# A change to a kernel

A Trainium2 kernel in Tile for eight cores. Each change is traced through the code before it is run; then its result is given, and at the end why.

## The inputs

From the reference program:

~~~python
D_MODEL = 2048
BATCH = 1
SEQ = 256
DEPTH = 1
CHUNK = 64
Q_BLOCK = 128
FOX_HEADS = 8
FOX_HEAD_DIM = 128
DIFF_HEADS = 8
DIFF_QK_DIM = 64
DIFF_HEAD_DIM = 2 * DIFF_QK_DIM
ROPE_DIM = DIFF_QK_DIM // 4
ROPE_THETA = 500000.0
D_FF = 5504
CONV_WIDTH = 3
EPS = 1e-6
NEG_INF = -1e30
FOX_W = FOX_HEADS * FOX_HEAD_DIM
DIFF_W = DIFF_HEADS * DIFF_HEAD_DIM
MIX_W = FOX_W + DIFF_W
IN_COLS = 3 * FOX_W + FOX_HEADS + 3 * DIFF_W
kernel_name = "hybrid_fox_diffattn_convffn"
_drawn_inputs = setup_float32
def setup_float32(seed: int = 0) -> dict:
    key = jax.random.key(0)
    ks = jax.random.split(key, 20)
    f32 = jnp.float32
    nrm = lambda k, shape, s: jax.random.normal(k, shape, f32) * s
    gain = lambda k, shape: 1.0 + 0.02 * jax.random.normal(k, shape, f32)
    return {
        "x": jax.random.normal(ks[0], (BATCH, SEQ, D_MODEL), f32),
        "norm1_g": gain(ks[1], (DEPTH, D_MODEL)),
        "w_in": nrm(ks[2], (DEPTH, D_MODEL, IN_COLS), D_MODEL ** -0.5),
        "b_forget": 3.0 + 0.5 * jax.random.normal(ks[3], (DEPTH, FOX_HEADS), f32),
        "fox_q_g": gain(ks[4], (DEPTH, FOX_HEAD_DIM)),
        "fox_k_g": gain(ks[5], (DEPTH, FOX_HEAD_DIM)),
        "diff_q_g": gain(ks[6], (DEPTH, DIFF_QK_DIM)),
        "diff_k_g": gain(ks[7], (DEPTH, DIFF_QK_DIM)),
        "lam_q1": nrm(ks[8], (DEPTH, DIFF_QK_DIM), 0.1),
        "lam_k1": nrm(ks[9], (DEPTH, DIFF_QK_DIM), 0.1),
        "lam_q2": nrm(ks[10], (DEPTH, DIFF_QK_DIM), 0.1),
        "lam_k2": nrm(ks[11], (DEPTH, DIFF_QK_DIM), 0.1),
        "diff_subln_g": gain(ks[12], (DEPTH, DIFF_HEAD_DIM)),
        "w_out": nrm(ks[13], (DEPTH, MIX_W, D_MODEL), MIX_W ** -0.5),
        "norm2_g": gain(ks[14], (DEPTH, D_MODEL)),
        "w_up": nrm(ks[15], (DEPTH, D_MODEL, 2 * D_FF), D_MODEL ** -0.5),
        "conv_w": nrm(ks[16], (DEPTH, CONV_WIDTH, 2 * D_FF), CONV_WIDTH ** -0.5),
        "conv_b": nrm(ks[17], (DEPTH, 2 * D_FF), 0.02),
        "w_down": nrm(ks[18], (DEPTH, D_FF, D_MODEL), D_FF ** -0.5),
    }
def setup_float32(seed=0):
    import zlib
    import numpy as np
    out = dict(_drawn_inputs(seed))
    spreads = {}
    factors = {'norm1_g': 2.754,
     'fox_q_g': 8.0,
     'fox_k_g': 8.0,
     'diff_q_g': 4.749,
     'diff_k_g': 5.14,
     'lam_k1': 8.0,
     'lam_q2': 8.0,
     'diff_subln_g': 5.8,
     'norm2_g': 4.179,
     'conv_b': 4.385}
    for name, (base, spread) in spreads.items():
        noise = np.random.default_rng([zlib.crc32(name.encode()), seed]).standard_normal(out[name].shape)
        drawn = base * np.exp(spread * noise) if base else spread * noise
        out[name] = __import__('jax').numpy.asarray(drawn.astype(out[name].dtype))
    for name, factor in factors.items():
        out[name] = (out[name] * factor).astype(out[name].dtype)
    return out
def setup_inputs():
    return {k: jnp.asarray(v).astype(jnp.bfloat16) for k, v in setup_float32(0).items()}
~~~

## The kernel

This version passes the check below.

~~~python
import numpy as np
import ml_dtypes
import concourse.bass as bass
from concourse import mybir
F32 = mybir.dt.float32
BF = mybir.dt.bfloat16
HF = mybir.dt.float16
ALU = mybir.AluOpType
ACTF = mybir.ActivationFunctionType
AX = mybir.AxisListType
ET = mybir.EngineType
GROUP = [list(range(8))]
EPS = 1e-6
S8 = ("core_a", "core_b", "hbm")
def input_shard_spec():
    return {
        "w_out": (None, None, S8),
        "w_down": (None, None, S8),
        "norm2_g": (None, S8),
    }
NF = 48
def _tables():
    cf = np.zeros((2, 128, NF), np.float32)
    cb = np.zeros((2, 128, 256), np.float32)
    p = np.arange(128)
    inv = 500000.0 ** (-np.arange(0, 16, 2, dtype=np.float32) / np.float32(16))
    for t in range(2):
        fox = 1.0 if t == 0 else 0.0
        nm = np.zeros(128) if t == 0 else ((p % 64) < 16).astype(np.float32)
        cf[t, :, 0] = fox
        cf[t, :, 1] = 1 - fox
        cf[t, :, 2] = fox * 128 ** -0.5
        cf[t, :, 3] = (1 - fox) * 64 ** -0.5
        cf[t, :, 4] = 1.0 if t == 0 else (p < 64)
        cf[t, :, 5] = 0.0 if t == 0 else (p >= 64)
        cf[t, :, 6] = (1 / 128 if t == 0 else 1 / 64) ** 0.5
        cf[t, :, 7] = EPS
        cf[t, :, 8] = nm
        cf[t, :, 9] = 1 - nm
        cf[t, :, 10] = -0.5 * (1 - fox)
        cf[t, :, 11] = 1.0
        for b in range(2):
            ang = (p + 128 * b).astype(np.float32)[:, None] * inv[None, :]
            cf[t, :, 16 + 16 * b : 24 + 16 * b] = np.cos(ang) if t else 1.0
            cf[t, :, 24 + 16 * b : 32 + 16 * b] = np.sin(ang) if t else 0.0
        cf[t, :, 12] = -fox
        ok = (p[None, :] <= p[:, None]) if t == 0 else ((p[None, :] // 64) <= (p[:, None] // 64))
        m = np.where(ok, 0.0, -1e30)
        cb[t, :, 0:128] = m
        cb[t, :, 128:256] = -fox * (p[:, None] <= p[None, :])
    return cf, cb.astype(ml_dtypes.bfloat16), np.eye(128, dtype=ml_dtypes.bfloat16), np.eye(128, dtype=np.float16)
def _pb(ap, n):
    return ap[0:1, :].broadcast_to([128, n])
def kernel(tc, ins, outs):
    nc = tc.nc
    V, A, P, T, SP = nc.vector, nc.scalar, nc.gpsimd, nc.tensor, nc.sync
    x, w_in, w_out = ins["x"], ins["w_in"], ins["w_out"]
    w_up, w_down, out = ins["w_up"], ins["w_down"], outs[0]
    cf_np, cb_np, id_np, idh_np = _tables()
    cf_d = nc.inline_tensor(cf_np, name="cfconst")
    cb_d = nc.inline_tensor(cb_np, name="cbconst")
    id_d = nc.inline_tensor(id_np, name="idconst")
    idh_d = nc.inline_tensor(idh_np, name="idhconst")
    def rsq(dst, src, eps, scale=-0.5):
        A.activation(dst, src, ACTF.Ln, bias=eps)
        return A.activation(dst, dst, ACTF.Exp, scale=scale)
    def sync_after(inst, prev):
        tc.add_manual_dep(inst, prev.name, mybir.DependencyInfo(mybir.DependencyClass.Sync, mybir.DependencyReason.DATA), reason="pace")
    with tc.sbuf_pool(name="sb", bufs=1) as sb, tc.tile_pool(name="ps", bufs=2, space=bass.MemoryType.PSUM) as ps:
        def st(shape, dt, name):
            return sb.tile(shape, dt, name=name)
        def pst(shape, dt, tag):
            return ps.tile(shape, dt, tag=tag, name="ps" + tag, bufs={"v": 1, "x": 1}.get(tag, 2))
        pid = SP.partition_id()
        ty = pid // 4
        jj = pid % 4
        ident = st([128, 128], BF, "ident")
        identh = st([128, 128], HF, "identh")
        g1r = st([16, 128], BF, "g1r")
        g2r = st([2, 128], BF, "g2r")
        A.dma_start(out=ident[:], in_=id_d[:, :])
        A.dma_start(out=g1r[:], in_=ins["norm1_g"][0, :].rearrange("(k p) -> k p", p=128))
        xs = sb.tile([128, 2, 2048], BF, name="xs", tag="xs")
        wq = sb.tile([128, 16, 512], BF, name="wq", tag="wq")
        wv = st([128, 16, 256], BF, "wv")
        wz = st([128, 16, 2], BF, "wz")
        cf = st([128, NF], F32, "cf")
        cb = st([128, 256], BF, "cb")
        qoff = ty * 3080 + jj * 256
        def wsl(k0, kn, off, n):
            return w_in[0, k0 * 128 : (k0 + kn) * 128, bass.ds(off, n)].rearrange("(k p) c -> p k c", p=128)
        def ldw(k0, kn, j):
            dst = wq[:, k0 : k0 + kn, 256 * j : 256 * j + 256] if j < 2 else wv[:, k0 : k0 + kn, :]
            SP.dma_start(out=dst, in_=wsl(k0, kn, qoff + 1024 * j, 256))
        SP.dma_start(out=xs[:, 0, 0:1024], in_=x[0, 0:128, 0:1024])
        SP.dma_start(out=xs[:, 0, 1024:2048], in_=x[0, 0:128, 1024:2048])
        for c in range(4):
            ldw(4 * c, 4, 0)
            ldw(4 * c, 4, 1)
            if c == 1:
                SP.dma_start(out=cf[:], in_=cf_d[bass.ds(ty, 1), :, :].rearrange("a p f -> (a p) f"))
        SP.dma_start(out=wz[:], in_=wsl(0, 16, jj * 2 + 3072, 2))
        bfr = st([128, 2], BF, "bfr")
        SP.dma_start(out=bfr[:], in_=_pb(ins["b_forget"][:, bass.ds(jj * 2, 2)], 2))
        for c in range(2):
            SP.dma_start(out=xs[:, 1, 1024 * c : 1024 * c + 1024], in_=x[0, 128:256, 1024 * c : 1024 * c + 1024])
        SP.dma_start(out=identh[:], in_=idh_d[:, :])
        ldw(0, 8, 2)
        SP.dma_start(out=cb[:], in_=cb_d[bass.ds(ty, 1), :, :].rearrange("a p f -> (a p) f"))
        ldw(8, 8, 2)
        prow = st([1, 640], BF, "prow")
        def ldrow(lst):
            for nm, o, n in lst:
                P.dma_start(out=prow[:, o : o + n], in_=ins[nm][0:1, :])
        ldrow([("fox_q_g", 0, 128), ("fox_k_g", 128, 128), ("diff_q_g", 256, 64), ("diff_k_g", 320, 64)])
        ldrow([("lam_q1", 384, 64), ("lam_k1", 448, 64), ("lam_q2", 512, 64), ("lam_k2", 576, 64)])
        subr = st([128, 1], BF, "subr")
        P.dma_start(out=subr[:], in_=ins["diff_subln_g"][0, :].rearrange("(p o) -> p o", o=1))
        P.dma_start(out=g2r[:], in_=ins["norm2_g"][0, :].rearrange("(k p) -> k p", p=128))
        xo = st([128, 2, 256], BF, "xo")
        SP.dma_start(out=xo[:], in_=x[0, :, bass.ds(pid * 256, 256)].rearrange("(b p) c -> p b c", p=128))
        wo = st([128, 16, 256], BF, "wo")
        pace = []
        def paced(out_, in_, depth=3):
            i = SP.dma_start(out=out_, in_=in_)
            if len(pace) >= depth:
                sync_after(_ins(i), _ins(pace[-depth]))
            pace.append(i)
        for c in range(4):
            paced(wo[:, 4 * c : 4 * c + 4], w_out[0, 512 * c : 512 * c + 512, :].rearrange("(k p) c -> p k c", p=128))
        wu = st([128, 16, 1376], BF, "wu")
        goff = pid * 688
        cvr = st([11, 4, 128], BF, "cvr")
        V.memset(cvr[:], 0.0)
        def ldu(c0, c1):
            for g in range(2):
                for c in range(4):
                    paced(wu[:, 4 * c : 4 * c + 4, 688 * g + c0 : 688 * g + c1],
                          w_up[0, 512 * c : 512 * c + 512, bass.ds(goff + 5504 * g + c0, c1 - c0)].rearrange("(k p) c -> p k c", p=128))
        ldu(0, 256)
        for g in range(2):
            o = goff + 5504 * g
            SP.dma_start(out=cvr[5 * g : 5 * g + 5, 0:3, :], in_=ins["conv_w"][0, :, bass.ds(o, 640)].rearrange("j (i p) -> i j p", p=128))
            SP.dma_start(out=cvr[5 * g : 5 * g + 5, 3, :], in_=ins["conv_b"][0, bass.ds(o, 640)].rearrange("(i p) -> i p", p=128))
            SP.dma_start(out=cvr[10:11, 0:3, 64 * g : 64 * g + 48], in_=ins["conv_w"][0:1, :, bass.ds(o + 640, 48)])
            SP.dma_start(out=cvr[10:11, 3, 64 * g : 64 * g + 48], in_=ins["conv_b"][0:1, bass.ds(o + 640, 48)])
        ldu(256, 512)
        ldu(512, 688)
        wd = st([128, 8, 6, 256], BF, "wd")
        for r in range(8):
            paced(wd[:, r, 0:5], w_down[0, r * 688 : r * 688 + 640, :].rearrange("(k p) c -> p k c", p=128))
        paced(wd[0:48, :, 5, :], w_down[0].rearrange("(r q) c -> q r c", q=688)[640:688])
        A.preload_act_table_set("natural_log_exp_and_others")
        fl, dl, ffs, dds, m0, m1, ssc, epc, nmc, omc, mhd, one, nfx = (cf[:, i : i + 1] for i in range(13))
        onesb = st([128, 128], BF, "onesb")
        V.memset(onesb[:], 1.0)
        onef = st([1, 1], F32, "onef")
        V.memset(onef[:], 1.0)
        def warm(n):
            w = pst([128, 512], F32, "v")
            for _ in range(n):
                T.matmul(w[:, 0:256], wrm[:, 0:128], wrm[:], start=True, stop=True)
        gt = st([128, 18], F32, "gt")
        wrm = st([128, 256], BF, "wrm")
        V.memset(wrm[:], 0.0)
        junk = st([128, 2048], BF, "junk")
        ssp = st([128, 2, 4], F32, "ssp")
        ssx = st([128, 2], F32, "ssx")
        r1 = st([128, 2], F32, "r1")
        epr = st([128, 2], F32, "epr")
        epe = st([128, 1], F32, "epe")
        V.memset(epe[:], EPS)
        cco = st([128, 2], F32, "cco")
        V.memset(cco[:], 1.0)
        xT = st([128, 16, 256], HF, "xT")
        G = st([128, 2, 128], F32, "G")
        gcol = st([128, 4], F32, "gcol")
        CC = st([128, 2, 2, 16], HF, "CC")
        SS = st([128, 2, 2, 16], HF, "SS")
        Gr = st([128, 2, 16], F32, "Gr")
        gsub = st([128, 1], F32, "gsub")
        U = st([128, 128], F32, "U")
        kT = st([128, 2, 256], HF, "kT")
        vS = st([128, 2, 256], HF, "vS")
        lf = st([128, 2, 2], F32, "lf")
        Ms = [[st([128, 8, 128], HF, f"M{b}{h}") for h in range(2)] for b in range(2)]
        Xs = [[st([128, 8, 128], HF, f"X{b}{h}") for h in range(2)] for b in range(2)]
        x1 = [st([128, 2, 128], HF, f"x1{b}") for b in range(2)]
        R2 = [st([128, 128], F32, f"R2{b}") for b in range(2)]
        vb = st([128, 6, 2, 258], BF, "vb")
        cvf = st([128, 4, 11], F32, "cvf")
        wl = st([128, 16, 112], BF, "wl")
        act = [[st([128, 2, 128], BF, f"act{b}{g}") for g in range(3)] for b in range(2)]
        ATw = sb.tile([128, 4, 8, 2, 128], BF, name="ATw", tag="wq")
        ATx = [st([128, 8, 2, 128], BF, f"ATx{g}") for g in range(2)]
        AT = [[ATw[:, g] for g in range(3)], [ATw[:, 3], ATx[0][:], ATx[1][:]]]
        fs = [st([128, 256], BF, f"fs{b}") for b in range(2)]
        fax = sb.tile([128, 2, 2048], BF, name="fax", tag="xs")
        P.memset(vb[:, :, :, 0:2], 0.0)
        P.memset(wl[:, :, 48:64], 0.0)
        for b in range(2):
            P.memset(act[b][2][:], 0.0)
        xpt = {}
        def xpose(b, c):
            xpt[b, c] = pst([128, 4, 128], BF, "s" if b and c < 2 else "t")
            for k in range(4):
                T.transpose(xpt[b, c][:, k], xs[:, b, (4 * c + k) * 128 : (4 * c + k + 1) * 128], ident[:])
        def xcopy(b, p, eng):
            src = xpt[b, p // 2][:, 2 * (p % 2) : 2 * (p % 2) + 2]
            ts = slice(b * 128, b * 128 + 128)
            if eng == "V":
                V.tensor_tensor(xT[:, 2 * p : 2 * p + 2, ts], src, gt[:, 2 * p : 2 * p + 2].unsqueeze(2).broadcast_to([128, 2, 128]), ALU.mult)
            else:
                for k in range(2):
                    A.activation(xT[:, 2 * p + k, ts], src[:, k], ACTF.Copy, scale=gt[:, 2 * p + k : 2 * p + k + 1])
        def ssq(b, c, n):
            w = 2048 // n
            A.activation(junk[:, c * w : (c + 1) * w], xs[:, b, c * w : (c + 1) * w], ACTF.Square, scale=2048 ** -0.5, accum_out=ssp[:, b, c : c + 1])
        def ssqfin(b, n):
            V.tensor_reduce(ssx[:, b : b + 1], ssp[:, b, 0:n], AX.X, ALU.add)
            rsq(r1[:, b : b + 1], ssx[:, b : b + 1], epe[:])
            V.tensor_scalar(epr[:, b : b + 1], ssx[:, b : b + 1], EPS, EPS, ALU.add, ALU.mult)
        qks = [pst([128, 512], F32, "a") for _ in range(2)]
        def qkp(b, k0, k1):
            for k in range(k0, k1):
                T.matmul(qks[b][:], xT[:, k, b * 128 : (b + 1) * 128], wq[:, k], start=(k == 0), stop=(k == 15))
        def gains():
            pg = pst([128, 384], F32, "s")
            T.matmul(pg[:], onesb[0:1, :], prow[:, 0:384], start=True, stop=True)
            for j in range(2):
                s_f, s_d = (ffs, dds) if j == 0 else (fl, dl)
                V.tensor_scalar(G[:, j].rearrange("p (a b) -> p a b", a=2), pg[:, 256 + 64 * j : 320 + 64 * j].unsqueeze(1).broadcast_to([128, 2, 64]), s_d, None, ALU.mult)
                V.scalar_tensor_tensor(G[:, j], pg[:, 128 * j : 128 * j + 128], s_f, G[:, j], ALU.mult, ALU.add)
            V.tensor_scalar(Gr[:], G[:, :, 0:16], dl, fl, ALU.mult, ALU.add)
            for b in range(2):
                cs = cf[:, 16 + 16 * b : 24 + 16 * b].unsqueeze(1).broadcast_to([128, 2, 8])
                sn = cf[:, 24 + 16 * b : 32 + 16 * b].unsqueeze(1).broadcast_to([128, 2, 8])
                for hh in range(2):
                    P.tensor_tensor(CC[:, b, :, 8 * hh : 8 * hh + 8], Gr[:, :, 8 * hh : 8 * hh + 8], cs, ALU.mult)
                    P.tensor_tensor(SS[:, b, :, 8 * hh : 8 * hh + 8], Gr[:, :, 8 * hh : 8 * hh + 8], sn, ALU.mult)
            P.tensor_copy(out=U[:], in_=cb[:, 128:256])
            P.tensor_scalar(gsub[:], subr[:], 0.8, dl, ALU.mult, ALU.mult)
            P.tensor_scalar(gsub[:], gsub[:], fl, None, ALU.add)
        def gains_col():
            pt = pst([128, 2], F32, "s")
            for j in range(2):
                T.matmul(pt[:, j : j + 1], G[0:1, j], onef[:], start=(j == 0), stop=True, skip_group_check=True)
            V.tensor_scalar(gcol[:, 0:2], pt[:], omc, nmc, ALU.mult, ALU.add)
            V.tensor_scalar(gcol[:, 2:3], gcol[:, 0:1], m0, None, ALU.mult)
            V.tensor_scalar(gcol[:, 3:4], gcol[:, 0:1], m1, None, ALU.mult)
        ls = st([128, 4], F32, "ls")
        lp = st([128, 2, 64], F32, "lp")
        nl = st([128, 1], F32, "nl")
        def lam_a():
            pl = pst([128, 4, 64], F32, "x")
            T.matmul(pl[:], onesb[0:1, :], prow[:, 384:640].rearrange("p (a b) -> p a b", a=4), start=True, stop=True)
            V.tensor_copy(out=lp[:], in_=pl[:, 0:4:2])
            V.tensor_tensor(lp[:], lp[:], pl[:, 1:4:2], ALU.mult)
            V.tensor_reduce(ls[:, 0:2], lp[:], AX.X, ALU.add)
        def lam_b():
            A.activation(ls[:, 2:4], ls[:, 0:2], ACTF.Exp)
        def lam_c():
            V.scalar_tensor_tensor(nl[:], ls[:, 3:4], -0.2, ls[:, 2:3], ALU.add, ALU.subtract)
            V.tensor_scalar(cco[:, 1:2], nl[:], dl, None, ALU.mult)
        class Blk:
            pass
        B_ = [Blk(), Blk()]
        for b in range(2):
            z = B_[b]
            z.sq = st([128, 512], F32, f"sq{b}")
            z.ss = st([128, 8], F32, f"ss{b}")
            z.se = st([128, 8], F32, f"se{b}")
            z.y = st([128, 512], HF, f"y{b}")
            z.t1 = st([128, 2, 4, 16], HF, f"t1{b}")
            z.t2 = st([128, 2, 4, 16], HF, f"t2{b}")
            z.z = st([128, 2], F32, f"z{b}")
            z.za = st([128, 2], F32, f"za{b}")
            z.qm = st([128, 2, 2, 128], HF, f"qm{b}")
            z.pr = st([128, 2, 2, 128 * (b + 1)], HF, f"pr{b}")
            z.mx = st([128, 4], F32, f"mx{b}")
            z.sm = st([128, 4], F32, f"sm{b}")
            z.dg = st([128, 4, 128], HF, f"dg{b}")
            z.aT = st([128, 2, b + 1, 128], HF, f"aT{b}")
            z.so = st([128, 2, 128], BF, f"so{b}")
            z.rs = st([128, 2, 128], F32, f"rs{b}")
            z.mo = st([128, 2, 128], HF, f"mo{b}")
            z.xg = st([128, 2, 128], HF, f"xg{b}")
            z.sx = st([128, 2, 128], BF, f"sx{b}")
            z.srow = st([1, 128], BF, f"srow{b}")
            z.sall = st([1, 8, 128], BF, f"sall{b}")
            z.s = [None, None]
            z.o = [None, None]
            z.xp = [None, None]
        def sqs(b):
            z = B_[b]
            for j in range(2):
                js = slice(256 * j, 256 * j + 256)
                A.activation(z.sq[:, js], qks[b][:, js], ACTF.Square, scale=ssc)
                V.tensor_reduce(z.ss[:, 4 * j : 4 * j + 4], z.sq[:, js].rearrange("p (g d) -> p g d", d=64), AX.X, ALU.add)
            sv, sev = (t[:].rearrange("p (g c) -> p g c", c=2) for t in (z.ss, z.se))
            for c in range(2):
                V.scalar_tensor_tensor(sev[:, :, c], sv[:, :, 1 - c], fl, sv[:, :, c], ALU.mult, ALU.add)
        def ses(b):
            rsq(B_[b].se[:], B_[b].se[:], epr[:, b : b + 1])
        def ynorm(b):
            z = B_[b]
            for j in range(2):
                js = slice(256 * j, 256 * j + 256)
                V.tensor_tensor(z.y[:, js].rearrange("p (g d) -> p g d", d=64), qks[b][:, js].rearrange("p (g d) -> p g d", d=64),
                                z.se[:, 4 * j : 4 * j + 4].unsqueeze(2).broadcast_to([128, 4, 64]), ALU.mult)
            yv = z.y[:].rearrange("p (j g d) -> p j g d", j=2, d=64)
            bc = lambda t: t[:, b].unsqueeze(2).broadcast_to([128, 2, 4, 16])
            V.tensor_tensor(z.t1[:], yv[:, :, :, 0:16], bc(CC), ALU.mult)
            V.tensor_tensor(z.t2[:], yv[:, :, :, 0:16], bc(SS), ALU.mult)
            V.tensor_tensor(yv[:, :, :, 0:8], z.t1[:, :, :, 0:8], z.t2[:, :, :, 8:16], ALU.subtract)
            V.tensor_tensor(yv[:, :, :, 8:16], z.t1[:, :, :, 8:16], z.t2[:, :, :, 0:8], ALU.add)
        pvs = [None, None]
        def vp(b, k0, k1):
            if k0 == 0:
                pvs[b] = pst([128, 256], F32, "v")
            for k in range(k0, k1):
                T.matmul(pvs[b][:], xT[:, k, b * 128 : (b + 1) * 128], wv[:, k], start=(k == 0), stop=(k == 15))
        def vcopy(b):
            A.activation(vS[:, b], pvs[b][:], ACTF.Copy, scale=r1[:, b : b + 1])
        def zp(b):
            z = B_[b]
            z.pz = pst([128, 2], F32, "x")
            for k in range(16):
                T.matmul(z.pz[:], xT[:, k, b * 128 : (b + 1) * 128], wz[:, k], start=(k == 0), stop=(k == 15))
        def zv(b):
            z = B_[b]
            V.scalar_tensor_tensor(z.z[:], z.pz[:], r1[:, b : b + 1], bfr[:], ALU.mult, ALU.add)
            V.scalar_tensor_tensor(z.za[:], z.z[:], -1.0, z.z[:], ALU.mult, ALU.min)
        def za(b):
            z = B_[b]
            A.activation(z.za[:], z.za[:], ACTF.Exp)
            A.activation(z.za[:], z.za[:], ACTF.Ln, bias=one)
        def zf(b):
            z = B_[b]
            V.scalar_tensor_tensor(lf[:, b], z.z[:], 0.0, z.za[:], ALU.min, ALU.subtract)
        def ytr(b):
            z = B_[b]
            z.ptk = pst([128, 2, 128], HF, "t")
            z.ptq = pst([128, 2, 128], HF, "t")
            for i in (2, 3, 0, 1):
                T.transpose((z.ptk if i > 1 else z.ptq)[:, i % 2], z.y[:, i * 128 : (i + 1) * 128], identh[:])
        def qkm(b):
            z = B_[b]
            A.activation(kT[:, :, b * 128 : (b + 1) * 128], z.ptk[:], ACTF.Copy, scale=gcol[:, 1:2])
            V.tensor_scalar(z.qm[:, 0], z.ptq[:], gcol[:, 2:3], None, ALU.mult)
            V.tensor_scalar(z.qm[:, 1], z.ptq[:], gcol[:, 3:4], None, ALU.mult)
        def scores(b, h):
            z = B_[b]
            kn = 128 * (b + 1)
            s = z.s[h] = pst([128, 2, kn], F32, "s")
            T.matmul(s[:, 0, 0:128], lf[:, 0, h : h + 1].broadcast_to([128, 128]), U[:], start=True, stop=False, skip_group_check=True)
            if b:
                T.matmul(s[:, 0, 128:256], lf[:, 0, h : h + 1].broadcast_to([128, 128]), nfx.broadcast_to([128, 128]), start=False, stop=False, skip_group_check=True)
                T.matmul(s[:, 0, 128:256], lf[:, 1, h : h + 1].broadcast_to([128, 128]), U[:], start=False, stop=False, skip_group_check=True)
            for c in range(2):
                T.matmul(s[:, c], z.qm[:, c, h], kT[:, h, 0:kn], start=False, stop=False, skip_group_check=True)
            T.matmul(s[:, :, kn - 128 : kn], ident[:], cb[:, 0:128].unsqueeze(1).broadcast_to([128, 2, 128]), start=False, stop=True, skip_group_check=True)
        def smax(b, h):
            z = B_[b]
            V.tensor_reduce(z.mx[:, 2 * h : 2 * h + 2], z.s[h][:], AX.X, ALU.max, negate=True)
        def sexp(b, h):
            z = B_[b]
            for c in range(2):
                i = 2 * h + c
                A.activation(z.pr[:, h, c], z.s[h][:, c], ACTF.Exp, bias=z.mx[:, i : i + 1], accum_out=z.sm[:, i : i + 1])
        def sdiag(b, h):
            z = B_[b]
            hs = slice(2 * h, 2 * h + 2)
            V.reciprocal(z.sm[:, hs], z.sm[:, hs])
            V.tensor_tensor(z.sm[:, hs], z.sm[:, hs], cco[:], ALU.mult)
            for c in range(2):
                i = 2 * h + c
                V.tensor_scalar(z.dg[:, i], identh[:], z.sm[:, i : i + 1], None, ALU.mult)
        def pam(b, h):
            z = B_[b]
            z.pa = pst([128, b + 1, 128], F32, "x")
            for kb in range(b + 1):
                for c in range(2):
                    T.matmul(z.pa[:, kb], z.pr[:, h, c, kb * 128 : (kb + 1) * 128], z.dg[:, 2 * h + c], start=(c == 0), stop=(c == 1), skip_group_check=True)
            A.activation(z.aT[:, h], z.pa[:], ACTF.Copy)
        def av(b, h):
            z = B_[b]
            z.o[h] = pst([128, 128], F32, "s")
            for kb in range(b + 1):
                T.matmul(z.o[h][:], vS[:, kb, h * 128 : (h + 1) * 128], z.aT[:, h, kb], start=(kb == 0), stop=(kb == b))
            A.activation(z.so[:, h], z.o[h][:], ACTF.Square, scale=128 ** -0.5)
        def pn(b, h):
            z = B_[b]
            pn_ = pst([128, 128], F32, "t")
            T.matmul(pn_[:], onesb[:], z.so[:, h], start=True, stop=True)
            A.activation(z.rs[:, h], pn_[:], ACTF.Ln, bias=epc)
            A.activation(z.rs[:, h], z.rs[:, h], ACTF.Exp, scale=mhd)
            V.scalar_tensor_tensor(z.mo[:, h], z.o[h][:], gsub[:], z.rs[:, h], ALU.mult, ALU.mult)
            gather(Ms[b][h], z.mo[:, h], f"m{b}{h}")
        def op_half(b, kk, h):
            z = B_[b]
            cs = slice(kk * 128, (kk + 1) * 128)
            if h == 0:
                z.xp[kk] = pst([128, 128], F32, "xs"[kk])
                T.matmul(z.xp[kk][:], xo[:, b, cs], ident[:], start=True, stop=False)
            for r in range(8):
                T.matmul(z.xp[kk][:], wo[:, 2 * r + h, cs], Ms[b][h][:, r], start=False, stop=(h == 1 and r == 7))
        def op_send(b, kk):
            z = B_[b]
            V.tensor_scalar(z.xg[:, kk], z.xp[kk][:], gt[:, 16 + kk : 17 + kk], None, ALU.mult)
            gather(Xs[b][kk], z.xg[:, kk], f"x{b}{kk}")
            A.activation(z.sx[:, kk], z.xp[kk][:], ACTF.Square, scale=2048 ** -0.5)
        def op_sum(b):
            z = B_[b]
            sp_ = pst([1, 128], F32, "t")
            for kk in range(2):
                T.matmul(sp_[:], onesb[:, 0:1], z.sx[:, kk], start=(kk == 0), stop=(kk == 1))
            A.activation(z.srow[:], sp_[:], ACTF.Copy)
            gather(z.sall, z.srow[:], f"s{b}")
            for kk in range(2):
                V.tensor_copy(out=x1[b][:, kk], in_=z.xp[kk][:])
        def op_r2(b):
            rp = pst([128, 128], F32, "t")
            for r in range(8):
                T.matmul(rp[:], onesb[0:1, :], B_[b].sall[:, r], start=(r == 0), stop=(r == 7))
            rsq(R2[b][:], rp[:], epc)
        us = {}
        uc = [0]
        def up_mm(b, i, g, j0=0, j1=16):
            key = (b, i)
            if key not in us:
                uc[0] += 1
                us[key] = pst([128, 2, 128], F32, "aav"[uc[0] % 3])
            u = us[key]
            M = 128 if i < 5 else 112
            for j in range(j0, j1):
                k = 2 * (j % 8) + j // 8
                w = wl[:, k] if i == 5 else wu[:, k, 688 * g + i * 128 : 688 * g + i * 128 + 128]
                T.matmul(u[0:M, g], w, Xs[b][j // 8][:, j % 8], start=(j == 0), stop=(j == 15), skip_group_check=True)
        c3s = {}
        def conv(b, i):
            u = us[b, i]
            t0 = 2 + b * 128
            if i < 5:
                V.tensor_tensor(vb[:, i, :, t0 : t0 + 128], u[:], R2[b][:].unsqueeze(1).broadcast_to([128, 2, 128]), ALU.mult)
                parts = [(vb[:, i, g], i + 5 * g, 128) for g in range(2)]
            else:
                V.tensor_tensor(vb[0:112, 5, 0, t0 : t0 + 128], u[0:112, 0], R2[b][0:112], ALU.mult)
                parts = [(vb[0:112, 5, 0], 10, 112)]
            c1s = []
            for src, ci, M in parts:
                c1 = sb.tile([128, 128], F32, name="c1", bufs=4)
                A.activation(c1[0:M], src[:, t0 : t0 + 128], ACTF.Identity, scale=cvf[0:M, 2, ci : ci + 1], bias=cvf[0:M, 3, ci : ci + 1])
                c1s.append(c1)
            res = []
            for (src, ci, M), c1 in zip(parts, c1s):
                c2 = sb.tile([128, 128], F32, name="c2", bufs=3)
                V.scalar_tensor_tensor(c2[0:M], src[:, t0 - 1 : t0 + 127], cvf[0:M, 1, ci : ci + 1], c1[0:M], ALU.mult, ALU.add)
                c3 = sb.tile([128, 128], BF, name="c3", bufs=16)
                V.scalar_tensor_tensor(c3[0:M], src[:, t0 - 2 : t0 + 126], cvf[0:M, 0, ci : ci + 1], c2[0:M], ALU.mult, ALU.add)
                res.append(c3)
            c3s[b, i] = res
        def glu(b, i):
            dst = act[b][i // 2][:, i % 2]
            sg = sb.tile([128, 128], BF, name="sg", bufs=3)
            if i < 5:
                cg, cv_ = c3s[b, i]
                A.activation(sg[:], cg[:], ACTF.Silu)
                V.tensor_tensor(dst, sg[:], cv_[:], ALU.mult)
            else:
                (cg,) = c3s[b, i]
                vl = sb.tile([128, 128], BF, name="vl")
                A.activation(sg[0:48], cg[0:48], ACTF.Silu)
                A.activation(vl[0:48], cg[64:112], ACTF.Copy)
                V.tensor_tensor(dst[0:48], sg[0:48], vl[0:48], ALU.mult)
        def send_act(b, g):
            gather(AT[b][g], act[b][g][:], f"a{b}{g}", "R p n f -> S p R n f")
        def down(b, gorder):
            ov = out[0, b * 128 : (b + 1) * 128, :].rearrange("p (r f) -> p r f", r=8)
            halves = [(0, 256)] if b == 0 else [(0, 128), (128, 256)]
            for hi, (c0, c1) in enumerate(halves):
                d = pst([128, c1 - c0], F32, "s")
                for kk in range(c0 // 128, c1 // 128):
                    T.matmul(d[:, kk * 128 - c0 : (kk + 1) * 128 - c0], x1[b][:, kk], identh[:], start=(kk * 128 == c0), stop=False, skip_group_check=True)
                for gi, g in enumerate(gorder):
                    for n in range(2):
                        i = 2 * g + n
                        K = 128 if i < 5 else 48
                        for r in range(8):
                            T.matmul(d[:], AT[b][g][0:K, r, n], wd[0:K, r, i, c0:c1], start=False, stop=(gi == 2 and n == 1 and r == 7), skip_group_check=True)
                V.tensor_copy(out=fs[b][:, c0:c1], in_=d[:])
                fa = fax[:, b, 8 * c0 : 8 * c1].rearrange("p (r f) -> p r f", r=8)
                gather(fa, fs[b][:, c0:c1], f"f{b}{hi}")
                SP.dma_start(out=ov[:, :, c0:c1], in_=fa)
        def gather(dst, src, stream, pat="R p f -> S p R f"):
            with tc.collective(replica_groups=GROUP, shared_outs=[dst[:]], sems=1, stream=stream) as cc:
                inc = cc.remote_dma_broadcast_einops(dst[:], src, remote_sem=cc.sems[0], repeat=pat)
                cc.wait_inc(cc.sems[0], inc, acquire=[dst[:]])
        def prep_conv():
            pt = pst([128, 4, 12], BF, "t")
            for j in range(4):
                T.transpose(pt[:, j, 0:11], cvr[:, j], ident[0:11, 0:11])
            V.tensor_copy(out=cvf[:], in_=pt[:, :, 0:11])
            for g in range(2):
                P.tensor_copy(out=wl[:, :, 64 * g : 64 * g + 48], in_=wu[:, :, 688 * g + 640 : 688 * g + 688])
        with tc.manual_schedule(engines={ET.PE, ET.Activation, ET.DVE}):
            warm(12)
            pt = pst([128, 16], BF, "t")
            T.transpose(pt[:], g1r[:], ident[0:16, 0:16])
            V.tensor_copy(out=gt[:, 0:16], in_=pt[:])
            ssq(0, 0, 2)
            ssq(0, 1, 2)
            for c in range(2):
                xpose(0, c)
                xcopy(0, 2 * c, "V")
                xcopy(0, 2 * c + 1, "V")
            warm(6)
            qkp(0, 0, 4)
            for c in range(2, 4):
                xpose(0, c)
                xcopy(0, 2 * c, "V")
                xcopy(0, 2 * c + 1, "V")
            warm(4)
            qkp(0, 4, 8)
            ssqfin(0, 2)
            gains()
            warm(6)
            qkp(0, 8, 12)
            gains_col()
            warm(6)
            qkp(0, 12, 16)
            sqs(0)
            zp(0)
            zv(0)
            ses(0)
            za(0)
            lam_a()
            xpose(1, 0)
            xpose(1, 1)
            ynorm(0)
            zf(0)
            xcopy(1, 0, "V")
            xcopy(1, 2, "A")
            xcopy(1, 3, "A")
            warm(14)
            lam_b()
            lam_c()
            ytr(0)
            xcopy(1, 1, "V")
            qkm(0)
            ssq(1, 0, 4)
            vp(0, 0, 8)
            scores(0, 0)
            scores(0, 1)
            xpose(1, 2)
            xpose(1, 3)
            vp(0, 8, 16)
            smax(0, 0)
            smax(0, 1)
            sexp(0, 0)
            sexp(0, 1)
            xcopy(1, 4, "V")
            vcopy(0)
            sdiag(0, 0)
            pam(0, 0)
            qkp(1, 0, 4)
            sdiag(0, 1)
            xcopy(1, 5, "V")
            xcopy(1, 6, "V")
            xcopy(1, 7, "V")
            pam(0, 1)
            av(0, 0)
            qkp(1, 4, 6)
            pn(0, 0)
            av(0, 1)
            qkp(1, 6, 8)
            pn(0, 1)
            pt = pst([128, 2], BF, "t")
            T.transpose(pt[:], g2r[:], ident[0:2, 0:2])
            V.tensor_copy(out=gt[:, 16:18], in_=pt[:])
            for c in range(1, 4):
                ssq(1, c, 4)
            ssqfin(1, 4)
            qkp(1, 8, 16)
            zp(1)
            sqs(1)
            zv(1)
            ses(1)
            za(1)
            ynorm(1)
            zf(1)
            vp(1, 0, 16)
            vcopy(1)
            op_half(0, 0, 0)
            op_half(0, 1, 0)
            ytr(1)
            qkm(1)
            op_half(0, 0, 1)
            op_send(0, 0)
            op_half(0, 1, 1)
            op_send(0, 1)
            op_sum(0)
            scores(1, 0)
            smax(1, 0)
            sexp(1, 0)
            scores(1, 1)
            prep_conv()
            smax(1, 1)
            sdiag(1, 0)
            sexp(1, 1)
            op_r2(0)
            sdiag(1, 1)
            up_mm(0, 0, 0, 0, 8)
            up_mm(0, 0, 0, 8, 16)
            up_mm(0, 0, 1)
            pam(1, 0)
            conv(0, 0)
            pam(1, 1)
            up_mm(0, 1, 0)
            av(1, 0)
            av(1, 1)
            up_mm(0, 1, 1, 0, 8)
            pn(1, 0)
            pn(1, 1)
            up_mm(0, 1, 1, 8, 16)
            conv(0, 1)
            for i in (2, 3):
                for g in range(2):
                    up_mm(0, i, g)
                conv(0, i)
            op_half(1, 0, 0)
            op_half(1, 0, 1)
            op_send(1, 0)
            op_half(1, 1, 0)
            op_half(1, 1, 1)
            op_send(1, 1)
            up_mm(0, 4, 0)
            op_sum(1)
            up_mm(0, 4, 1)
            conv(0, 4)
            up_mm(0, 5, 0)
            op_r2(1)
            conv(0, 5)
            up_mm(1, 5, 0)
            for i in range(6):
                glu(0, i)
                if i % 2:
                    send_act(0, i // 2)
            conv(1, 5)
            glu(1, 5)
            for i in (4, 0, 1, 2, 3):
                for g in range(2):
                    up_mm(1, i, g)
                conv(1, i)
                glu(1, i)
                if i in (4, 1, 3):
                    send_act(1, i // 2)
            down(0, [0, 1, 2])
            down(1, [2, 0, 1])
def _ins(i):
    return i.ins if hasattr(i, "ins") else i
~~~

## The check

Each version is built for the chip and then run in the instruction-level simulator with its race detector on. The run must end, and the outputs must be finite and agree with the reference within bounds. A version can fail by a data race, a semaphore race, a deadlock, NaN or inf, wrong values, a read of memory that it has not written, or a refusal by the build. The simulator fills memory that was never written with NaN and refuses most reads of bytes that still belong to an earlier tile. Tile gives a tile its slot at its first write; tiles of one tag take their slots in the order in which the code first writes them, while other ready work may be reordered; a deadlock over slots is found when the kernel is built.

## Change 1, to the kernel above

~~~diff
--- before.py
+++ after.py
@@ -117,6 +117,15 @@
         subr = st([128, 1], BF, "subr")
         P.dma_start(out=subr[:], in_=ins["diff_subln_g"][0, :].rearrange("(p o) -> p o", o=1))
         P.dma_start(out=g2r[:], in_=ins["norm2_g"][0, :].rearrange("(k p) -> k p", p=128))
+        cvr = st([11, 4, 128], BF, "cvr")
+        V.memset(cvr[:], 0.0)
+        goffp = P.partition_id() * 688
+        for g in range(2):
+            o = goffp + 5504 * g
+            P.dma_start(out=cvr[5 * g : 5 * g + 5, 0:3, :], in_=ins["conv_w"][0, :, bass.ds(o, 640)].rearrange("j (i p) -> i j p", p=128))
+            P.dma_start(out=cvr[5 * g : 5 * g + 5, 3, :], in_=ins["conv_b"][0, bass.ds(o, 640)].rearrange("(i p) -> i p", p=128))
+            P.dma_start(out=cvr[10:11, 0:3, 64 * g : 64 * g + 48], in_=ins["conv_w"][0:1, :, bass.ds(o + 640, 48)])
+            P.dma_start(out=cvr[10:11, 3, 64 * g : 64 * g + 48], in_=ins["conv_b"][0:1, bass.ds(o + 640, 48)])
         xo = st([128, 2, 256], BF, "xo")
         SP.dma_start(out=xo[:], in_=x[0, :, bass.ds(pid * 256, 256)].rearrange("(b p) c -> p b c", p=128))
         wo = st([128, 16, 256], BF, "wo")
@@ -130,20 +139,12 @@
             paced(wo[:, 4 * c : 4 * c + 4], w_out[0, 512 * c : 512 * c + 512, :].rearrange("(k p) c -> p k c", p=128))
         wu = st([128, 16, 1376], BF, "wu")
         goff = pid * 688
-        cvr = st([11, 4, 128], BF, "cvr")
-        V.memset(cvr[:], 0.0)
         def ldu(c0, c1):
             for g in range(2):
                 for c in range(4):
                     paced(wu[:, 4 * c : 4 * c + 4, 688 * g + c0 : 688 * g + c1],
                           w_up[0, 512 * c : 512 * c + 512, bass.ds(goff + 5504 * g + c0, c1 - c0)].rearrange("(k p) c -> p k c", p=128))
         ldu(0, 256)
-        for g in range(2):
-            o = goff + 5504 * g
-            SP.dma_start(out=cvr[5 * g : 5 * g + 5, 0:3, :], in_=ins["conv_w"][0, :, bass.ds(o, 640)].rearrange("j (i p) -> i j p", p=128))
-            SP.dma_start(out=cvr[5 * g : 5 * g + 5, 3, :], in_=ins["conv_b"][0, bass.ds(o, 640)].rearrange("(i p) -> i p", p=128))
-            SP.dma_start(out=cvr[10:11, 0:3, 64 * g : 64 * g + 48], in_=ins["conv_w"][0:1, :, bass.ds(o + 640, 48)])
-            SP.dma_start(out=cvr[10:11, 3, 64 * g : 64 * g + 48], in_=ins["conv_b"][0:1, bass.ds(o + 640, 48)])
         ldu(256, 512)
         ldu(512, 688)
         wd = st([128, 8, 6, 256], BF, "wd")
@@ -389,11 +390,14 @@
             for kb in range(b + 1):
                 T.matmul(z.o[h][:], vS[:, kb, h * 128 : (h + 1) * 128], z.aT[:, h, kb], start=(kb == 0), stop=(kb == b))
             A.activation(z.so[:, h], z.o[h][:], ACTF.Square, scale=128 ** -0.5)
-        def pn(b, h):
-            z = B_[b]
-            pn_ = pst([128, 128], F32, "t")
-            T.matmul(pn_[:], onesb[:], z.so[:, h], start=True, stop=True)
-            A.activation(z.rs[:, h], pn_[:], ACTF.Ln, bias=epc)
+        def pnm(b, h):
+            z = B_[b]
+            z.pn = getattr(z, "pn", [None, None])
+            z.pn[h] = pst([128, 128], F32, "t")
+            T.matmul(z.pn[h][:], onesb[:], z.so[:, h], start=True, stop=True)
+            A.activation(z.rs[:, h], z.pn[h][:], ACTF.Ln, bias=epc)
+        def pnf(b, h):
+            z = B_[b]
             A.activation(z.rs[:, h], z.rs[:, h], ACTF.Exp, scale=mhd)
             V.scalar_tensor_tensor(z.mo[:, h], z.o[h][:], gsub[:], z.rs[:, h], ALU.mult, ALU.mult)
             gather(Ms[b][h], z.mo[:, h], f"m{b}{h}")
@@ -524,17 +528,16 @@
             qkp(0, 4, 8)
             ssqfin(0, 2)
             gains()
-            warm(6)
+            warm(4)
             qkp(0, 8, 12)
-            gains_col()
-            warm(6)
+            warm(2)
             qkp(0, 12, 16)
             sqs(0)
             zp(0)
+            gains_col()
+            ses(0)
             zv(0)
-            ses(0)
             za(0)
-            lam_a()
             xpose(1, 0)
             xpose(1, 1)
             ynorm(0)
@@ -542,9 +545,7 @@
             xcopy(1, 0, "V")
             xcopy(1, 2, "A")
             xcopy(1, 3, "A")
-            warm(14)
-            lam_b()
-            lam_c()
+            warm(8)
             ytr(0)
             xcopy(1, 1, "V")
             qkm(0)
@@ -552,29 +553,35 @@
             vp(0, 0, 8)
             scores(0, 0)
             scores(0, 1)
+            lam_a()
             xpose(1, 2)
             xpose(1, 3)
             vp(0, 8, 16)
             smax(0, 0)
+            lam_b()
             smax(0, 1)
             sexp(0, 0)
+            lam_c()
             sexp(0, 1)
             xcopy(1, 4, "V")
             vcopy(0)
             sdiag(0, 0)
             pam(0, 0)
-            qkp(1, 0, 4)
+            qkp(1, 0, 2)
             sdiag(0, 1)
             xcopy(1, 5, "V")
             xcopy(1, 6, "V")
             xcopy(1, 7, "V")
             pam(0, 1)
             av(0, 0)
-            qkp(1, 4, 6)
-            pn(0, 0)
+            qkp(1, 2, 3)
             av(0, 1)
-            qkp(1, 6, 8)
-            pn(0, 1)
+            pnm(0, 0)
+            qkp(1, 3, 4)
+            pnm(0, 1)
+            pnf(0, 0)
+            pnf(0, 1)
+            qkp(1, 4, 8)
             pt = pst([128, 2], BF, "t")
             T.transpose(pt[:], g2r[:], ident[0:2, 0:2])
             V.tensor_copy(out=gt[:, 16:18], in_=pt[:])
@@ -582,80 +589,90 @@
                 ssq(1, c, 4)
             ssqfin(1, 4)
             qkp(1, 8, 16)
-            zp(1)
             sqs(1)
-            zv(1)
-            ses(1)
-            za(1)
-            ynorm(1)
-            zf(1)
-            vp(1, 0, 16)
-            vcopy(1)
             op_half(0, 0, 0)
             op_half(0, 1, 0)
-            ytr(1)
-            qkm(1)
             op_half(0, 0, 1)
             op_send(0, 0)
             op_half(0, 1, 1)
             op_send(0, 1)
+            zp(1)
+            ses(1)
+            zv(1)
+            za(1)
+            vp(1, 0, 8)
             op_sum(0)
+            vp(1, 8, 16)
+            ynorm(1)
+            zf(1)
+            vcopy(1)
+            ytr(1)
+            qkm(1)
+            op_r2(0)
             scores(1, 0)
+            up_mm(0, 0, 0, 0, 8)
             smax(1, 0)
+            scores(1, 1)
+            up_mm(0, 0, 0, 8, 16)
+            prep_conv()
             sexp(1, 0)
-            scores(1, 1)
-            prep_conv()
             smax(1, 1)
             sdiag(1, 0)
             sexp(1, 1)
-            op_r2(0)
-            sdiag(1, 1)
-            up_mm(0, 0, 0, 0, 8)
-            up_mm(0, 0, 0, 8, 16)
             up_mm(0, 0, 1)
             pam(1, 0)
+            sdiag(1, 1)
             conv(0, 0)
+            up_mm(0, 1, 0)
             pam(1, 1)
-            up_mm(0, 1, 0)
             av(1, 0)
+            up_mm(0, 1, 1, 0, 8)
             av(1, 1)
-            up_mm(0, 1, 1, 0, 8)
-            pn(1, 0)
-            pn(1, 1)
+            pnm(1, 0)
+            pnm(1, 1)
             up_mm(0, 1, 1, 8, 16)
+            pnf(1, 0)
+            pnf(1, 1)
             conv(0, 1)
-            for i in (2, 3):
-                for g in range(2):
-                    up_mm(0, i, g)
-                conv(0, i)
+            up_mm(0, 2, 0)
+            up_mm(0, 2, 1)
+            conv(0, 2)
             op_half(1, 0, 0)
+            op_half(1, 1, 0)
             op_half(1, 0, 1)
             op_send(1, 0)
-            op_half(1, 1, 0)
             op_half(1, 1, 1)
             op_send(1, 1)
-            up_mm(0, 4, 0)
+            up_mm(0, 3, 0)
             op_sum(1)
-            up_mm(0, 4, 1)
-            conv(0, 4)
-            up_mm(0, 5, 0)
+            up_mm(0, 3, 1)
+            conv(0, 3)
+            up_mm(1, 0, 0)
             op_r2(1)
-            conv(0, 5)
-            up_mm(1, 5, 0)
-            for i in range(6):
+            up_mm(1, 0, 1)
+            conv(1, 0)
+            for i in range(4):
                 glu(0, i)
                 if i % 2:
                     send_act(0, i // 2)
-            conv(1, 5)
-            glu(1, 5)
-            for i in (4, 0, 1, 2, 3):
-                for g in range(2):
-                    up_mm(1, i, g)
+            glu(1, 0)
+            for i in (1, 2, 3):
+                up_mm(1, i, 0)
+                up_mm(1, i, 1)
                 conv(1, i)
                 glu(1, i)
-                if i in (4, 1, 3):
+                if i in (1, 3):
                     send_act(1, i // 2)
+            for b in range(2):
+                up_mm(b, 5, 0)
+                conv(b, 5)
+                glu(b, 5)
+                up_mm(b, 4, 0)
+                up_mm(b, 4, 1)
+                conv(b, 4)
+                glu(b, 4)
+                send_act(b, 2)
             down(0, [0, 1, 2])
-            down(1, [2, 0, 1])
+            down(1, [0, 1, 2])
 def _ins(i):
     return i.ins if hasattr(i, "ins") else i
~~~

### Trace

**Step 1. The hunks in order.**
- Hunk 1: tile `cvr`, its memset, and eight `conv_w`/`conv_b` loads move earlier, to the `P` queue, with `goffp = P.partition_id() * 688`.
- Hunk 2: the old `cvr` block and its `SP` loads go; `goff` stays for `ldu`.
- Hunk 3: `pn` splits into `pnm` (PSUM tag `t`, Ln) and `pnf` (Exp, `z.mo`, gather); the new attribute is `z.pn`.
- Hunk 4: `warm` counts shrink (tag `v`); `gains_col` (tag `s`) moves after `zp(0)`; `ses(0)` goes ahead of `zv(0)`; `lam_a` leaves.
- Hunk 5: `warm(14)` becomes `warm(8)`; `lam_b` and `lam_c` leave.
- Hunk 6: `lam_a/b/c` (tag `x`) re-enter around `scores(0,*)` and `smax`; `qkp(1,...)` is cut differently; `pnm`/`pnf` are placed.
- Hunk 7: block 1's `zp`, `zv`, `vp`, `ynorm`, `ytr` move after `op_half(0,*)` and `op_send(0,*)`; `op_sum(0)`, `op_r2(0)`, `up_mm` and `conv` are reordered; `down(1)` gets order `[0, 1, 2]`.

**Step 2. `cvr` on the Pool queue.** Does anything read `cvr` before it is filled? The reader is `T.transpose(pt[:, j, 0:11], cvr[:, j], ident[0:11, 0:11])` in `prep_conv`. Rows 0-4, 5-9 and 10 are loaded; columns 48-63 and 112-127 of row 10 keep the memset's zeros. The offset comes from Pool's own partition id, on the queue that issues the loads. No cast and no transpose is asked of them. The `cvr` name is now bound before its loads, and `goff` is still bound before `ldu`. This closes on the memset plus the four loads per `g`.

**Step 3. PSUM budget.** Tags `a`, `s`, `t` have 2 slots, and `bufs={"v": 1, "x": 1}` gives `v` and `x` one each: 8 banks in all, unchanged. What matters is when each slot is freed, under `tc.manual_schedule(engines={ET.PE, ET.Activation, ET.DVE})`, which leaves PE, ACT and DVE in code order.

**Step 4. Early part, tags `s` and `t`.** The `s` sequence is: `pg` (gains), `pt` (gains_col), `xpt[1,0]`, `xpt[1,1]`, `scores(0,0)`, `scores(0,1)`, `o[0]`, `o[1]`. `xpt[1,1]` needs gains_col's tile freed; its only reader, `V.tensor_scalar(gcol[:, 0:2], pt[:], omc, nmc, ...)`, stands earlier on DVE. `scores(0,0)` and `scores(0,1)` together need `xpt[1,0]` and `xpt[1,1]` freed, by `xcopy(1,1,"V")` and `xcopy(1,3,"A")`, also earlier. Tag `t`: `ptk`, `ptq`, then `xpt[1,2]`, `xpt[1,3]`, freed by `qkm(0)` before them; then `pn[0]`, `pn[1]`, needing `xcopy(1,4..7)`, all ahead. No cycle here. `gcol` is written before `qkm(0)` reads it.

**Step 5. The lambda move.** Is `cco[:, 1:2]` set before `sdiag(0,0)` multiplies by it? `lam_c()` stands before `sdiag(0, 0)` on DVE. ACT runs `lam_b` before `sexp(0,0)`, and DVE's `lam_c` waits on `lam_b` only, which waits on `lam_a`'s DVE ops already past. `pl` in tag `x` follows `z.pz` of block 0, whose only reader, `zv(0)`, comes earlier. Ordered.

**Step 6. `pnm`/`pnf`.** `getattr(z, "pn", [None, None])` creates the list on the first call and returns the same list on the second. `z.rs[:, h]` gets Ln in `pnm`, Exp in `pnf`, per `h`. `z.o[h]` stays in its `s` slot until `pnf`'s `V.scalar_tensor_tensor`. Between `av(0,1)` and `pnf(0,1)` no new `s` tile is written, so both `o` tiles fit. Block 1: `av(1,0)`, `av(1,1)`, then `pnf`; the next `s` writer is `op_half(1,1,0)`, afterwards. Fine.

**Step 7. Tag `x` around block 0's output projection.** The `x` sequence now is: `pz`(0), `pl`, `pa`(0,0), `pa`(0,1), `xp[0]` of block 0, `pz`(1), `pa`(1,0), and so on. `z.xp[kk] = pst([128, 128], F32, "xs"[kk])` gives kk=0 tag `x`. `xp[0]` first writes at `op_half(0, 0, 0)`, after `pa(0,1)` was freed by its ACT copy.

Which accesses hold `xp[0]`? The matmuls of `op_half(0,0,0)` and `op_half(0,0,1)`; in `op_send(0,0)` the `V.tensor_scalar(z.xg[:, kk], z.xp[kk][:], ...)` and the ACT Square; and in `op_sum(0)` the loop `V.tensor_copy(out=x1[b][:, kk], in_=z.xp[kk][:])`. The release waits for all of them, so the last holder is `op_sum(0)`.

The new order reads:
`op_send(0, 1)`, `zp(1)`, `ses(1)`, `zv(1)`, `za(1)`, `vp(1, 0, 8)`, `op_sum(0)`.

`zp(1)` does `z.pz = pst([128, 2], F32, "x")` and writes it with `T.matmul(z.pz[:], ...)`. With one `x` slot, this matmul must wait for `op_sum(0)`'s copy of `xp[0]`.

**Step 8. Can that copy run?** On DVE, between `op_send(0,1)` and `op_sum(0)`, stands `zv(1)`: `V.scalar_tensor_tensor(z.z[:], z.pz[:], r1[:, b : b + 1], bfr[:], ...)`. It reads `z.pz` of block 1, so it waits for `zp(1)`'s matmuls. DVE's queue is strict FIFO, as the Trainium skill's PSUM page says of the engine queues. So: `zp(1)` waits for the `x` slot; the slot waits for `V.tensor_copy` of `xp[0]`; that copy sits behind `zv(1)`; `zv(1)` waits for `zp(1)`. The loop is closed, and no event from another core enters it.

PE gives a second loop-like block: `op_sum(0)`'s own `sp_` matmul stands behind `zp(1)`, though the copy does not need it.

**Step 9. Did the old order avoid it?** Formerly `zp(1)` and `zv(1)` came before `op_half(0, 0, 0)`, so `pz`(1) was freed before `xp[0]` took the slot, and the next `x` writer, `pam(1,0)`, came after `op_sum(0)`. The change puts a second `x` tile inside the life of `xp[0]`. Could the copy be hoisted above `zv(1)`? DVE is listed in `manual_schedule`, so its order is that of the code.

**Step 10. Remaining places, briefly.** `"aav"[uc % 3]` for `up_mm`: `(0,0)` a, `(0,1)` v, `(0,2)` a, `(0,3)` a, `(1,0)` v; the `v` tile of `vp(1)` is read by `vcopy(1)` before `(0,1)`, and `qks[1]` is read by `ynorm(1)` before `(0,2)`. For each channel tile `conv(0,i)` precedes `conv(1,i)`, so the two-column halo in `vb` is written first. At most a dozen `c3` tiles live at once, against 16. `down(1, [0, 1, 2])` still puts `stop` at `gi == 2`, and group 2 is sent by `send_act(b, 2)` after `glu(b,4)` and `glu(b,5)`.

For block 1, `op_half(1,0,0)` to `op_sum(1)` has no other `x` writer between.

**Step 11. Weighing.** One fault stands: the single `x` slot is asked for by `zp(1)` while `xp[0]` of block 0 still awaits a reader queued behind `zv(1)`. It depends on no timing, and a cycle over slots is met while the kernel is built, ahead of any simulated value. The only doubt is whether the scheduler might move DVE work despite the manual order. The forecast is a deadlock.

Verdict before the run: it deadlocks (chance of passing: 4 in 100).

### Result

The version deadlocked.

~~~text
concourse.bass_interp.DeadlockException: Deadlock detected!
Tile psx_669 (needed by I-670, InstMatmult from kernel.py::330) is waiting for a slot of tag 'x' of pool 'ps' (bufs=1); all of that tag's slots are held by psx_619.
If the tiles on a line above must be live at the same time, raise bufs= for their tag or give some of them another tag.
Core 0, ins I-671, InstMatmult from kernel.py::330 deadlocked waiting for instruction I-670, InstMatmult from kernel.py::330 to start in instruction I-671
Core 0, ins I-672, InstMatmult from kernel.py::330 deadlocked waiting for instruction I-671, InstMatmult from kernel.py::330 to start in instruction I-672
Core 0, ins I-680, InstMatmult from kernel.py::330 deadlocked waiting for instruction I-679, InstMatmult from kernels/tile_own_2
~~~

## Trying a fix

Steps 7 to 9 found this fault. `psx_669`, needed by I-670, is likely `zp(1)`'s `z.pz`; `psx_619`, the single `x` slot's holder, is likely block 0's `xp[0]`; the last line is cut. The repair moves `zp(1)`, `zv(1)` and `za(1)` behind `op_sum(0)`.

~~~diff
--- before.py
+++ after.py
@@ -597,10 +597,10 @@
             op_half(0, 1, 1)
             op_send(0, 1)
+            ses(1)
+            vp(1, 0, 8)
+            op_sum(0)
             zp(1)
-            ses(1)
             zv(1)
             za(1)
-            vp(1, 0, 8)
-            op_sum(0)
             vp(1, 8, 16)
             ynorm(1)
~~~

The copy that frees `xp[0]` now precedes `zv(1)` on DVE, and what it needs is already ahead of `zp(1)`. Then `pz`(1) is read by `zv(1)` before `pam(1,0)` wants the slot. `zf(1)` and `scores(1, 0)` still follow. Bank counts do not change. The remaining risk is a second cycle or a race in the wide reordering that the deadlock hid; the walks over tags `s`, `t`, `a` and `v` show none, so a pass is likely. Chance of passing: 87 in 100.

The patched version passed the check.

The run confirms that the build no longer stops, and the check found no second fault behind the deadlock; the patched version was not run on a chip. The patch cures the fault and keeps the rest of the change. It gives up the places of `zp(1)`, `zv(1)` and `za(1)` ahead of `op_sum(0)`. By the code, moving `zv(1)` and `za(1)` alone behind `op_sum(0)` would break the cycle too; that was not run.

## Why change 1 failed

The rule comes from the code: `bufs={"v": 1, "x": 1}` gives tag `x` one slot, and `tc.manual_schedule(engines={ET.PE, ET.Activation, ET.DVE})` keeps DVE in code order. In the first kernel `zp(1)` and `zv(1)` preceded `op_half(0, 0, 0)`, and `pam(1, 0)` followed `op_sum(0)`, so no other `x` tile was wanted while `z.xp[0]` of block 0 was live. Change 1 puts both `zp(1)` and `zv(1)` between `op_send(0, 1)` and `op_sum(0)`, inside that life.

On a chip. The build stops while the instructions are being ordered, so no program exists and nothing reaches a chip.

The trace in hindsight. The forecast of a deadlock was right. Steps 7 and 8 decided it, and they hold: the single `x` slot, `op_sum(0)`'s copy as last reader, and `zv(1)` ahead of it on DVE. Recounted: eight banks (2+2+2+1+1), eight `conv_w`/`conv_b` loads, `up_mm` tags a, v, a, a, v, and at most ten live `c3` tiles, within step 10's "At most a dozen".

Step 8 cites the engine's FIFO queue, but the build stops earlier; step 9's code order under `manual_schedule` is what binds. The result settles step 11's doubt whether DVE work might be moved: it was not.

To carry over. When a reordering moves the first write of a tile, or an access of the tile whose slot it needs, list every access of the tile that holds the slot. Check that none stands, on an engine kept in code order, behind that first write or behind an instruction that waits for the new tile, directly or through others. A tag with one slot leaves the least room.
